# A change to a kernel

A Trainium2 kernel in raw Bass. Each change is traced through the code before it is run; then its result is given, and at the end why.

## The inputs

From the reference program:

~~~python
D_MODEL = 1024
BATCH = 1
SEQ = 256
DEPTH = 1
CHUNK = 64
RET_HEADS = 8
RET_QK_DIM = 64
RET_V_DIM = 128
DSA_HEADS = 8
DSA_HEAD_DIM = 64
DSA_KV_LATENT = 128
IDX_HEADS = 8
IDX_DIM = 64
IDX_TOPK = 256
Q_BLOCK = 128
N_BUCKETS = 32
MAX_DISTANCE = 128
N_GROUPS = 4
EXPERTS_PER_GROUP = 4
N_EXPERTS = N_GROUPS * EXPERTS_PER_GROUP
EXPERT_FF = 256
EXPERT_TOPK = 2
MOE_BLOCK = 4096
ROPE_BASE = 10000.0
NORM_EPS = 1e-6
GN_EPS = 1e-5
IN_SPLITS = (RET_HEADS * RET_QK_DIM, RET_HEADS * RET_QK_DIM, RET_HEADS * RET_V_DIM, RET_HEADS * RET_V_DIM,
             DSA_HEADS * DSA_HEAD_DIM, DSA_KV_LATENT, IDX_HEADS * IDX_DIM, IDX_DIM, IDX_HEADS)
D_IN = sum(IN_SPLITS)
MOBA_HEADS = 8
MOBA_HEAD_DIM = 64
MOBA_WIDTH = MOBA_HEADS * MOBA_HEAD_DIM
MOBA_BLOCK = 256
MOBA_TOPK = 3
MOBA_QCHUNK = 128
HGRN_HEADS = 4
HGRN_KDIM = 128
HGRN_VDIM = 128
HGRN_WIDTH = HGRN_HEADS * HGRN_VDIM
HGRN_CHUNK = 64
LOG_DECAY_MASK = -1e4
EXP_CLIP = 30.0
REL_BUCKETS = 32
REL_MAX_DIST = 2048
def setup_inputs(seed=0):
    out = dict(first_inputs(seed))
    for name, value in second_inputs(seed + 1).items():
        if name != "x":
            out[name + "_2"] = value
    return out
def setup_inputs(seed=0):
    import zlib
    import numpy as np
    out = dict(_drawn_inputs(seed))
    spreads = {}
    factors = {'b_ada': 6.07,
     'norm_mix_g': 3.943,
     'ret_gn_g': 7.783,
     'dsa_kv_norm_g': 8.0,
     'rel_bias': 3.607,
     'b_gate': 8.0,
     'norm_ffn_g': 3.242,
     'b_group_router': 8.0,
     'b_expert_router': 8.0,
     'q_norm_gain_2': 8.0,
     'k_norm_gain_2': 8.0,
     'hgrn_out_gain_2': 4.115,
     'rel_bias_2': 5.686}
    for name, (base, spread) in spreads.items():
        noise = np.random.default_rng([zlib.crc32(name.encode()), seed]).standard_normal(out[name].shape)
        drawn = base * np.exp(spread * noise) if base else spread * noise
        out[name] = jnp.asarray(drawn.astype(out[name].dtype))
    for name, factor in factors.items():
        out[name] = (out[name] * factor).astype(out[name].dtype)
    return out
~~~

## The kernel

This version passes the check below. Parts that the changes do not touch are left out, as marked.

~~~python
import math
from contextlib import ExitStack
import numpy as np
import concourse.bass as bass
from concourse import mybir
F32 = mybir.dt.float32
F32R = mybir.dt.float32r
U8 = mybir.dt.uint8
ALU = mybir.AluOpType
ACT = mybir.ActivationFunctionType
AX = mybir.AxisListType
NRAW = 4
# ... lines 13 to 19 left out
class Queue:
    def __init__(self, eng, sem):
        self.eng, self.sem, self.n, self.seen = eng, sem, 0, {}
    def wait(self, *waits):
        for w in waits:
# ... lines 25 to 29 left out
    def __call__(self, fn, *waits):
        self.wait(*waits)
        fn(self.eng).then_inc(self.sem, 1)
        self.n += 1
        return (self.sem, self.n)
class Land:
    def __init__(self, sem):
        self.sem, self.n = sem, 0
    def __call__(self, q, dst, src, *waits):
        q.wait(*waits)
        q.eng.dma_start(dst, src).then_inc(self.sem, 16)
        self.n += 16
        return (self.sem, self.n)
def program(nc, I, out):
    ctx = ExitStack()
    with ctx:
        def sb(name, shape, dt=F32):
            return ctx.enter_context(nc.sbuf_tensor("s_" + name, shape, dt))
        def sem(name):
            return ctx.enter_context(nc.semaphore("q_" + name))
        def land(name):
            return Land(sem("d_" + name))
        PB = [ctx.enter_context(nc.psum_tensor(f"p_{i}", [128, 512], F32)) for i in range(8)]
        PZ, PT, PM = PB[0:4], PB[4:6], PB[6:8]
# ... lines 54 to 56 left out
        Ah, Al = sb("Ah", [128, 8, 256], F32R), sb("Al", [128, 8, 256], F32R)
        Bh, Bl = sb("Bh", [128, 8, 256], F32R), sb("Bl", [128, 8, 256], F32R)
        Ch, Cl = sb("Ch", [128, 4, 256], F32R), sb("Cl", [128, 4, 256], F32R)
        X = sb("X", [128, 2, 1024])
        ZC01 = sb("ZC", [128, 2048])
        ZC = [ZC01[:, 1024 * j:1024 * j + 1024].rearrange("p (t d) -> p t d", t=2) for j in range(2)]
        GS = sb("GS", [128, 2, 2, 1024])
# ... lines 64 to 69 left out
        YR = sb("YR", [128, 2048])
# ... lines 71 to 79 left out
        mc = sb("mc", [128, 2, 16])
        mcols = sb("mcols", [128, 4, 8])
        ones = sb("ones", [128, 128])
        mhalf = sb("mhalf", [128, 32])
        st = sb("st", [128, 512])
# ... lines 85 to 96 left out
        pe, act, dve = Queue(nc.tensor, sem("pe")), Queue(nc.scalar, sem("act")), Queue(nc.vector, sem("dve"))
        pool, sp = Queue(nc.gpsimd, sem("pool")), Queue(nc.sync, sem("sp"))
# ... lines 99 to 104 left out
        zfree = [[], []]
# ... lines 106 to 113 left out
        lo_pool = [1 << 30]
# ... lines 115 to 125 left out
        def split_more(upto=1 << 30):
            while splitting[0] and count["split"] < min(count["load"], upto):
                i = count["split"]
                if count["hl"] >= count["used"] + NHL:
                    return
                r = raw[:, i % NRAW, :]
                s = count["hl"] % NHL
                count["hl"] += 1
                count["split"] += 1
                a = act(lambda e, s=s, r=r: e.activation(hi[:, s, :], r, ACT.Copy), raw_tok[i], hl_free[s])
                low = pool if i % lo_pool[0] == lo_pool[0] - 1 else dve
                d = low(lambda e, s=s, r=r: e.tensor_tensor(lo[:, s, :], r, hi[:, s, :].bitcast(F32), ALU.subtract), a)
                split_tok[i] = (s, [a, d])
                raw_release(i, d)
# ... lines 140 to 166 left out
        def piece(xh, xl, ks, banks, n, first, last, waits, bank_waits, nk=2):
            while None in [waits[k // 2] for k in ks]:
# ... lines 169 to 172 left out
            ts = []
            for tt in range(2):
# ... lines 175 to 180 left out
                ts.append(pe(run, toks, [waits[k // 2] for k in ks], bank_waits[tt]))
# ... lines 182 to 184 left out
        def chunk(xh, xl, waits, n=512, nk=8, pumps=1):
# ... lines 186 to 188 left out
            for h in range(nk // 2):
                t = piece(xh, xl, range(2 * h, 2 * h + 2), banks, n, h == 0, h == nk // 2 - 1, waits, [zfree[b], zfree[b]])
                pump(pumps)
            return b, banks, t
        def ld_cols(wt, c0, c1, k0, nk=2):
            def parts(r):
                v = r.rearrange("p (k n) -> p k n", k=nk)
                src = wt.rearrange("(k p) n -> p k n", p=128)
                return [(v[:, :, 0:c1 - c0], src[:, k0:k0 + nk, c0:c1])]
# ... lines 198 to 234 left out
        for e in range(17):
            if e < 16:
                loads.extend(w13(e, h) for h in range(4))
            if e:
                loads.extend(one_k(I["w_exp_down"][e - 1], k) for k in range(2))
        loads.extend(one_k(I["w_ple_2"], k) for k in range(2))
# ... lines 241 to 281 left out
        t_mh = pool(lambda e: e.memset(mhalf[:, :], -0.5))
# ... lines 283 to 285 left out
        def load_bias(a, *waits):
            toks = []
            for tt in range(2):
# ... lines 289 to 292 left out
                toks.append(one_land(f"bias{a}{tt}")(pool, dst, src, t_scr, *waits))
# ... lines 294 to 319 left out
        sn_free = [None]
        mod_tok = {}
        cols_of = {0: 0, 1: 0, 2: 1, 3: 1, 6: 2, 7: 2, 8: 3, 9: 3}
        def ada_products(bank, *waits):
            n = ada_n[0]
            ada_n[0] += 1
            for hs in ((0,), (1,)) if n < 4 else ((0, 1),):
                def run(e, hs=hs):
                    for h in hs:
                        w = ada_place(2 * n + h).rearrange("p (k n) -> p k n", k=4)
                        for j in range(4):
                            r = e.matmul(bank[32 * j:32 * j + 32, :], CS[:, 4 * h + j, :], w[:, j, :],
                                         start=h == 0, stop=h == 1, tile_position=(0, 32 * j))
                    return r
                t = pe(run, [ada_tok[2 * n + h] for h in hs], t_cs, *waits)
                for h in hs:
                    ada_done[2 * n + h] = t
                ada_more(8 if n < 4 else 20)
            return n, t
        def ada_sum(n, bank, t, sn, *waits):
            if n < 4:
                tc = dve(lambda e: e.tensor_copy(sn, bank[:, :]), t, *waits)
            else:
                tc = act(lambda e: e.activation(sn, bank[:, :], ACT.Copy), t, *waits)
                mfree[0] = [tc]
                yield
            if n in cols_of:
# ... lines 347 to 350 left out
                tp = pe(run, tc, t_blob, *mfree[1])
                m, c = cols_of[n], 4 * (n % 2)
                t = dve(lambda e: e.tensor_reduce(mcols[:, m, c:c + 4], PM[1][:, :].rearrange("p (j g c) -> p j g c", j=4, g=4)[:, :, :, 0],
                                                  AX.X, ALU.add), tp)
            else:
                G, c = (G1 if n < 6 else G2), 512 * (n % 2)
                tp = pe(lambda e: e.matmul(PM[1][:, :], ones[:, :], sn, start=True, stop=True), tc, t_ones, *mfree[1])
                t = dve(lambda e: e.tensor_tensor(G[:, c:c + 512], PM[1][:, :], G[:, c:c + 512], ALU.add), tp, t_g)
            sn_free[0] = tp
            mfree[1] = [t]
            mod_tok[n] = t
        def ada_steps():
            n, t = ada_products(PM[0], mfree[0])
            yield from ada_sum(n, PM[0], t, SN[:, :], sn_free[0])
# ... lines 365 to 367 left out
        def rstd(dst, ssq, n, count, eps, *waits):
            t = pool(lambda e: e.tensor_scalar(dst, ssq, 1.0 / count, eps, ALU.mult, ALU.add), *waits)
            return pool(lambda e: e.tensor_tensor(dst, dst, mhalf[:, 0:n], ALU.pow), t, t_mh)
        def rms_rows(src, dst, scol, *waits):
            out_t = []
            toks = []
            for tt in range(2):
                toks.append(act(lambda e, tt=tt: e.activation(dst[:, tt, :], src[:, tt, :], ACT.Square,
                                                              accum_out=st[:, scol + tt:scol + tt + 1]), *waits))
            r = rstd(st[:, scol + 2:scol + 4], st[:, scol:scol + 2], 2, 1024.0, 1e-6, toks)
            for tt in range(2):
                out_t.append(dve(lambda e, tt=tt: e.tensor_scalar(dst[:, tt, :], src[:, tt, :],
                                                                  st[:, scol + 2 + tt:scol + 3 + tt], None, ALU.mult), r))
            return out_t
        ti = [0]
        def to_cols(src, K, dh, dl, toks, scale=None, bias=None, full=None, after=(), ks=None):
            got = []
            for k0 in ks or range(0, K, 2):
                b = ti[0] % 2
                ti[0] += 1
                def run(e, k0=k0, b=b):
                    for k in range(2):
                        for tt in range(2):
                            r = e.transpose(PT[b][:, 256 * k + 128 * tt:256 * k + 128 * tt + 128],
                                            src(tt, k0 + k), ident)
                    return r
                t = pe(run, toks, t_blob, *tfree[b])
                p2 = PT[b][:, :].rearrange("p (k t) -> p k t", k=2)
                if scale is None:
                    a = act(lambda e, k0=k0, p2=p2: e.activation(dh[:, k0:k0 + 2, :], p2, ACT.Copy), t, *after)
                    d = dve(lambda e, k0=k0, p2=p2: e.tensor_tensor(dl[:, k0:k0 + 2, :], p2,
                                                                   dh[:, k0:k0 + 2, :].bitcast(F32), ALU.subtract), a)
                    tfree[b] = [a, d]
                    got.append([a, d])
                elif full is None:
                    ds = []
                    for k in range(2):
                        a = act(lambda e, k=k: e.activation(dh[:, k0 + k, :], p2[:, k, :], ACT.Copy,
                                                            scale=scale[:, k0 + k:k0 + k + 1]), t, *after)
                    for k in range(2):
                        d = dve(lambda e, k=k: e.scalar_tensor_tensor(
                            out=dl[:, k0 + k, :], in0=p2[:, k, :], scalar=scale[:, k0 + k:k0 + k + 1],
                            in1=dh[:, k0 + k, :].bitcast(F32), op0=ALU.mult, op1=ALU.subtract), a)
                    tfree[b] = [a, d]
                    got.append([a, d])
                else:
                    ds = []
                    for k in range(2):
                        ds.append(dve(lambda e, k=k, k0=k0, p2=p2: e.tensor_scalar(
                            full[:, k0 + k, :], p2[:, k, :], scale[:, k0 + k:k0 + k + 1], bias[:, k0 + k:k0 + k + 1],
                            ALU.mult, ALU.add), t, *after))
                    tfree[b] = ds
                    a = act(lambda e, k0=k0: e.activation(dh[:, k0:k0 + 2, :], full[:, k0:k0 + 2, :], ACT.Copy), ds, *after)
                    d = dve(lambda e, k0=k0: e.tensor_tensor(dl[:, k0:k0 + 2, :], full[:, k0:k0 + 2, :],
                                                            dh[:, k0:k0 + 2, :].bitcast(F32), ALU.subtract), a)
                    got.append([a, d])
            return got
        def later(got, ks, skip, *args, **kw):
            def steps():
                for _ in range(skip):
                    yield
                for k0 in ks:
                    got[k0 // 2] = to_cols(*args, ks=(k0,), **kw)[0]
                    yield
            bg.insert(0, steps())
        def cols_ahead(*args, **kw):
            got = [*to_cols(*args, ks=(0, 2), **kw), None, None]
            later(got, (4, 6), 0, *args, **kw)
            return got
        def turn(src, dst, toks, after, engine=None, scale=None):
            got = []
            for k0 in range(0, 4, 2):
                b = ti[0] % 2
                ti[0] += 1
                def run(e, k0=k0, b=b):
                    for k in range(2):
                        for tt in range(2):
                            r = e.transpose(PT[b][:, 256 * k + 128 * tt:256 * k + 128 * tt + 128],
                                            src[:, tt, 128 * (k0 + k):128 * (k0 + k) + 128], ident)
# ... lines 447 to 449 left out
                if scale is None:
                    t = act(lambda e, k0=k0, p2=p2: e.activation(dst[:, k0:k0 + 2, :], p2, ACT.Copy), t, *after)
                else:
                    t = dve(lambda e, k0=k0, p2=p2: e.tensor_scalar(dst[:, k0:k0 + 2, :], p2, scale, None, ALU.mult), t, *after)
# ... lines 454 to 456 left out
        def copy_z(banks, dst, t, *after):
            a = act(lambda e: e.activation(dst(0), banks[0][:, :], ACT.Copy), t[0], *after)
            d = dve(lambda e: e.tensor_copy(dst(1), banks[1][:, :]), t[1], *after)
            return [a, d]
        def attend(qT, kT, v, bias, O, t_q, t_k, t_v, t_b, o_after):
            res = tk["attend res"] = []
            l_free, p_free = [], []
            for tt in range(2):
# ... lines 465 to 469 left out
                for g in range(2):
# ... lines 471 to 478 left out
                    for par in range(2):
                        d = dve(lambda e, par=par, g=g, Lv=Lv, bv=bv, ns=ns: e.scalar_tensor_tensor(
                            out=Lv[:, 4 * g + par:4 * g + 4:2, :],
                            in0=PM[par][:, :].rearrange("p (h s) -> p h s", h=2)[:, :, 0:ns], scalar=0.125,
                            in1=bv[:, 4 * g + par:4 * g + 4:2, :], op0=ALU.mult, op1=ALU.add), t, t_b, l_free)
# ... lines 484 to 488 left out
                mx = dve(lambda e, Lv=Lv, tt=tt: e.tensor_reduce(st[:, 32 + 8 * tt:40 + 8 * tt], Lv, AX.X, ALU.max), lt)
                nm = dve(lambda e, tt=tt: e.tensor_scalar(st[:, 48 + 8 * tt:56 + 8 * tt], st[:, 32 + 8 * tt:40 + 8 * tt], -1.0, None, ALU.mult), mx)
                ex = []
                for h in range(8):
                    ex.append(act(lambda e, h=h, Lv=Lv, tt=tt: e.activation(
                        Lv[:, h, :], Lv[:, h, :], ACT.Exp, bias=st[:, 48 + 8 * tt + h:49 + 8 * tt + h],
                        accum_out=st[:, 64 + 8 * tt + h:65 + 8 * tt + h]), nm))
                rc = dve(lambda e, tt=tt: e.reciprocal(st[:, 80 + 8 * tt:88 + 8 * tt], st[:, 64 + 8 * tt:72 + 8 * tt]), ex)
# ... lines 497 to 530 left out
                p_free = [t]
                rb = st[:, 80 + 8 * tt:88 + 8 * tt].unsqueeze(2).broadcast_to([128, 8, 64])
                d = dve(lambda e, tt=tt, rb=rb: e.tensor_tensor(
                    O[:, tt, :].rearrange("p (h d) -> p h d", h=8), PM[0][:, :].rearrange("p (h d) -> p h d", h=8), rb, ALU.mult),
                    t, rc, *o_after)
                mfree[0] = [d]
                res.append(d)
                yield
        XR = YR[:, :].rearrange("p (t d) -> p t d", t=2)
        sns = [L[:, 512 * n:512 * n + 512] for n in range(4)]
        tp = [ada_products(PZ[0])]
        t_x = one_land("x")(sp, X[:, :, :], I["x"][0].rearrange("(t p) d -> p t d", p=128))
        tp.append(ada_products(PZ[1]))
        list(ada_sum(tp[0][0], PZ[0], tp[0][1], sns[0]))
        tp.append(ada_products(PZ[2]))
# ... lines 546 to 555 stand in the diff
        mb = VC[:, 47:79].rearrange("p (m c) -> p m c", m=4)
        t_mb = dve(lambda e: e.tensor_tensor(mcols[:, 0:2, :], mcols[:, 0:2, :], mb[:, 0:2, :], ALU.add), mod_tok[0], mod_tok[1], mod_tok[2], mod_tok[3], t_vc)
# ... lines 558 to 567 stand in the diff
            split_more()
            i, s, toks = take()
            wh, wl = wview(s, 4)
            def run(e, h=h, wh=wh, wl=wl):
                for tt in range(2):
                    for j in range(4):
                        k = 4 * h + j
                        r = mm3(e, banks[tt][:, 0:256], Ah[:, k, tt * 128:tt * 128 + 128], Al[:, k, tt * 128:tt * 128 + 128],
                                wh[:, j, :], wl[:, j, :], h == 0 and j == 0, h == 1 and j == 3)
                return r
            t = pe(run, toks, t_u[2 * h:2 * h + 2], zfree[0])
            used(s, t)
        ada_more(20)
        ak = []
        for tt in range(2):
            ak.append(act(lambda e, tt=tt: e.activation(KV[:, tt, :], banks[tt][:, 0:128], ACT.Square, accum_out=st[:, 4 + tt:5 + tt]), t))
        t_r = rstd(st[:, 6:8], st[:, 4:6], 2, 128.0, 1e-6, ak)
        t_kv, t_ik, t_iw = [], [], []
        for tt in range(2):
# ... lines 587 to 589 left out
            t_kv.append(dve(lambda e, tt=tt: e.tensor_scalar(KV[:, tt, :], banks[tt][:, 0:128], st[:, 6 + tt:7 + tt], None, ALU.mult), t, t_r, ak))
        zfree[0] = [*ak, *t_ik, *t_iw, *t_kv]
# ... lines 592 to 600 left out
        def dsa():
# ... lines 602 to 632 left out
            for tt in (1, 0):
                ns = 128 * (tt + 1)
                for g in range(2):
# ... lines 636 to 643 left out
                    for par in range(2):
                        rv = L[:, 512 * par:512 * par + 512].rearrange("p (h s) -> p h s", h=2)[:, :, 0:ns]
                        a = act(lambda e, par=par, rv=rv, ns=ns: e.activation(
                            rv, PM[par][:, :].rearrange("p (h s) -> p h s", h=2)[:, :, 0:ns], ACT.Relu), t, r_free[par], t_u)
                        mfree[par] = [a]
                        for j in range(2):
# ... lines 650 to 654 left out
                            else:
                                d = dve(lambda e, rv=rv, w=w, j=j, tt=tt, ns=ns: e.scalar_tensor_tensor(
                                    out=sc[:, tt, 0:ns], in0=rv[:, j, :], scalar=w, in1=sc[:, tt, 0:ns],
                                    op0=ALU.mult, op1=ALU.add), a, sc_t[tt])
# ... lines 659 to 668 left out
            for tt in (1, 0):
                ns = 128 * (tt + 1)
                d = dve(lambda e, tt=tt, ns=ns: e.scalar_tensor_tensor(
                    out=W[:, 1, tt, 0:ns], in0=sc[:, tt, 0:ns], scalar=64 ** -0.5 * 8 ** -0.5, in1=adm[:, tt, 0:ns],
                    op0=ALU.mult, op1=ALU.add), sc_t[tt])
                for r in range(8):
                    a, bb = W[:, (r + 1) % 2, tt, 0:ns], W[:, r % 2, tt, 0:ns]
                    d = dve(lambda e, a=a: e.max(st[:, 96:104], a), d)
                    d = dve(lambda e, a=a, bb=bb: e.match_replace(bb, st[:, 96:104], a, TAKEN), d)
# ... lines 678 to 681 left out
                sel_t.append(pool(lambda e, bv=bv, tt=tt, ns=ns: e.tensor_tensor(
                    bv, bv, sc[:, tt, 0:ns].unsqueeze(1).broadcast_to([128, 8, ns]), ALU.add), d, t_bias))
# ... lines 684 to 691 left out
            tk["dsa t_C"] = to_cols(lambda tt, k: DO[:, tt, 128 * k:128 * k + 128], 4, Ch, Cl, t_o)
            yield
        def retention():
# ... lines 695 to 708 left out
            for h2 in range(4):
# ... lines 710 to 735 left out
                for tt in range(2):
                    for j in range(2):
# ... lines 738 to 740 left out
                        s1 = dve(lambda e, c=c, q=q: e.bn_stats(st[:, q:q + 6], PT[0][:, c:c + 128]), t)
                        s2 = dve(lambda e, h=h, tt=tt, q=q: e.bn_aggr(st[:, 256 + 16 * tt + 2 * h:258 + 16 * tt + 2 * h], st[:, q:q + 6]), s1)
# ... lines 743 to 748 left out
            mv = st[:, 256:288].rearrange("p (t h a) -> p t h a", t=2, a=2)
            rs = st[:, 288:304].rearrange("p (t h) -> p t h", t=2)
            t = pool(lambda e: e.tensor_scalar(rs, mv[:, :, :, 1], 1e-5, None, ALU.add), res)
            t = pool(lambda e: e.tensor_tensor(rs, rs, mhalf[:, 0:16].rearrange("p (t h) -> p t h", t=2), ALU.pow), t, t_mh)
# ... lines 753 to 765 left out
            for k0 in range(0, 8, 2):
                t_B.extend(to_cols(lambda tt, k: YO[:, tt, 128 * k:128 * k + 128], 8, Bh, Bl, t_y, g_ret, ks=(k0,)))
# ... lines 768 to 773 left out
        for j, name in enumerate(first_block):
            b, banks, t = chunk(Ah, Al, t_u)
            lo_pool[0] = 2
            if name in ("iq", "dq"):
                z = ZC[0] if name == "iq" else ZC[1]
                ready[name] = copy_z(banks, lambda tt: z[:, tt, :], t)
                zfree[b] = ready[name]
            elif name in ("rq", "rk"):
# ... lines 782 to 791 left out
                for tt in range(2):
# ... lines 793 to 798 left out
                    for a in range(2):
                        ss = rope_s[:, tt, 32 * a:32 * a + 32].unsqueeze(1).broadcast_to([128, 8, 32])
                        ds.append(dve(lambda e, p=p, tmp=tmp, ss=ss, a=a: e.tensor_tensor(tmp[:, :, a, :], p[:, :, 1 - a, :], ss, ALU.mult),
                                      t, t_u, free_zc.get(tt)))
                    d = pool(lambda e, zz=zz, tmp=tmp: e.tensor_tensor(zz, zz, tmp, ALU.add), d0, ds)
                    free_zc[tt] = d
                    got.append(d)
                    zfree[b] = [*zfree[b], d0, *ds] if tt else [d0, *ds]
                ready[name] = got
            elif name in ("rv0", "rv1"):
                c = 512 * (name == "rv1")
                ready[name] = copy_z(banks, lambda tt: RV[:, tt, c:c + 512], t, t_u)
                zfree[b] = ready[name]
            else:
# ... lines 813 to 817 left out
                zfree[b] = fr
            if ada_n[0] < 10:
                ada_chunk()
        def gate(w, n, b, banks, t, bias):
            fr = []
            for tt in range(2):
                z = GS[:, w, tt, 512 * n:512 * n + 512]
                if bias:
                    d = dve(lambda e, tt=tt, z=z: e.tensor_tensor(z, banks[tt][:, :], z, ALU.add), t, t_gs)
                    a = act(lambda e, z=z: e.activation(z, z, ACT.Sigmoid), d)
                else:
                    d = a = act(lambda e, tt=tt, z=z: e.activation(z, banks[tt][:, :], ACT.Sigmoid), t, t_Bm, tk["hgrn qk"])
                fr.append(d)
                t_gate[(w, tt, n)] = a
            zfree[b] = fr
        def branch(w, n, b, banks, t):
            fr = []
            for tt in range(2):
# ... lines 836 to 838 left out
                if w == 0:
                    m = GS[:, 1, tt, 512 * n:512 * n + 512]
                    d = (pool if tt else dve)(lambda e, z=z, m=m: e.tensor_tensor(m, m, z, ALU.add), d, m_tok[(tt, n)])
                m_tok[(tt, n)] = d
            zfree[b] = fr
        t_gs = [one_land(f"gs{tt}{w}")(pool, GS[:, w, tt, :], I["b_gate"][:, 1024 * w:1024 * w + 1024].broadcast_to([128, 1024]),
                                       ada_done[18], ada_done[19]) for w in range(2) for tt in range(2)]
        t_gate, m_tok = {}, {}
        M = GS[:, 1, :, :]
        for w in range(2):
            for n in range(2):
                gate(w, n, *chunk(Ah, Al, t_u), True)
        while "dsa t_C" not in tk:
            pump()
        for n in range(2):
            branch(1, n, *chunk(Ch, Cl, tk["dsa t_C"], nk=4))
        finish()
        ada_after[20], ada_after[21], ada_after[22], ada_after[23] = t_y, (pe.sem, pe.n), tk["retention res"], tk["retention res"]
        ada_more(24)
# ... lines 858 to 864 stand in the diff
        def add_to_x(n, toks):
            return [(pool if tt else dve)(lambda e, tt=tt: e.tensor_tensor(
                X[:, tt, 512 * n:512 * n + 512], X[:, tt, 512 * n:512 * n + 512], ZC[n][:, tt, :], ALU.add), toks[tt]) for tt in range(2)]
        def squares(src, junk, n, c, *waits):
            return [act(lambda e, tt=tt: e.activation(junk[:, tt, 512 * n:512 * n + 512], src[:, tt, 512 * n:512 * n + 512], ACT.Square,
                                                      accum_out=st[:, c + 2 * n + tt:c + 2 * n + tt + 1]), *waits) for tt in range(2)]
        X2 = PP[:, :].rearrange("p (t d) -> p t d", t=2)
        t_h, t_sq = [], []
        for n in range(2):
            b, banks, t = chunk(Ah, Al, t_Bm)
            zfree[b] = gained(G1, n, banks, t, mod_tok[4], mod_tok[5], tk["retention turned"], t_xr)
            got = add_to_x(n, zfree[b])
            t_h += got
            if n:
                list(ada_steps())
            t_sq += squares(X, X2, n, 480, got, tk["retention res"])
        list(ada_steps())
        t = pool(lambda e: e.tensor_tensor(st[:, 8:10], st[:, 480:482], st[:, 482:484], ALU.add), t_sq)
        r = rstd(st[:, 10:12], st[:, 8:10], 2, 1024.0, 1e-6, t)
        t_x2 = [dve(lambda e, tt=tt: e.tensor_scalar(X2[:, tt, :], X[:, tt, :], st[:, 10 + tt:11 + tt], None, ALU.mult), r) for tt in range(2)]
        t_mb = dve(lambda e: e.tensor_tensor(mcols[:, 2:4, :], mcols[:, 2:4, :], mb[:, 2:4, :], ALU.add), mod_tok[6], mod_tok[7], mod_tok[8], mod_tok[9])
        t_m2 = dve(lambda e: e.scalar_tensor_tensor(out=mc[:, 0, 8:16], in0=mcols[:, 3, :], scalar=1.0, in1=g_ffn,
                                                    op0=ALU.add, op1=ALU.mult), t_mb, t_vc)
        uF2 = YR[:, :].rearrange("p (k t) -> p k t", k=8)
        t_u2 = cols_ahead(lambda tt, k: X2[:, tt, 128 * k:128 * k + 128], 8, Bh, Bl, t_x2, mc[:, 0, 8:16], mcols[:, 2, :], uF2,
                       after=[t_m2, t_mb, (pe.sem, pe.n)])
        def router():
# ... lines 892 to 897 left out
            t_rl = dve(lambda e: e.tensor_tensor(rl[:, :, :], PM[0][:, 0:64].rearrange("p (t n) -> p t n", t=2)[:, :, 0:20],
                                                 RB[:, :].unsqueeze(1).broadcast_to([128, 2, 20]), ALU.add), t, t_rb)
            mfree[0] = [t_rl]
            def v2(c, n):
                return st[:, c:c + 2 * n].rearrange("p (t n) -> p t n", t=2)
            def bc(a, n):
                return a.broadcast_to([128, 2, n])
            def first_max(val, n, rev, c, *waits):
                m, k, km, o = v2(c, 1), v2(c + 2, n), v2(c + 2 + 2 * n, 1), v2(c + 4 + 2 * n, n)
                d0 = dve(lambda e: e.tensor_reduce(m, val, AX.X, ALU.max), *waits)
                d = dve(lambda e: e.tensor_tensor(k, val, bc(m, n), ALU.is_equal), d0)
                d = dve(lambda e: e.tensor_tensor(k, k, rev.unsqueeze(1).broadcast_to([128, 2, n]), ALU.mult), d)
                d = dve(lambda e: e.tensor_reduce(km, k, AX.X, ALU.max), d)
# ... lines 911 to 917 left out
            dgs = dve(lambda e: e.tensor_reduce(gs, ge, AX.X, ALU.add), a1)
            big = v2(340, 4)
            d = dve(lambda e: e.tensor_scalar(big, go, 1e30, -1e30, ALU.mult, ALU.add), d)
            em = v2(348, 16)
            d = dve(lambda e: e.tensor_tensor(em.rearrange("p t (g j) -> p t g j", g=4), el.rearrange("p t (g j) -> p t g j", g=4),
                                              big.unsqueeze(3).broadcast_to([128, 2, 4, 4]), ALU.add), d)
            m1, o1, d = first_max(em, 16, rev16, 380, d)
            em2 = v2(448, 16)
            d = dve(lambda e: e.scalar_tensor_tensor(out=em2, in0=o1, scalar=TAKEN, in1=em, op0=ALU.mult, op1=ALU.add), d)
# ... lines 927 to 931 left out
            d = dve(lambda e: e.tensor_reduce(m2, em2, AX.X, ALU.max), t_em2, tk["retention res"])
            d = dve(lambda e: e.tensor_tensor(k2, em2, bc(m2, 16), ALU.is_equal), d)
            d = dve(lambda e: e.tensor_tensor(k2, k2, rev16.unsqueeze(1).broadcast_to([128, 2, 16]), ALU.mult), d)
            d = dve(lambda e: e.tensor_reduce(km2, k2, AX.X, ALU.max), d)
# ... lines 936 to 939 left out
            d = dve(lambda e: e.scalar_tensor_tensor(out=dn, in0=ev, scalar=1.0, in1=gs, op0=ALU.add, op1=ALU.mult), a, dgs)
            d = dve(lambda e: e.reciprocal(wv, dn), d)
            d = dve(lambda e: e.tensor_tensor(o2, o2, bc(ev, 16), ALU.mult), d)
            d = dve(lambda e: e.tensor_tensor(o2, o2, o1, ALU.add), d)
            t_gates = dve(lambda e: e.tensor_tensor(gates[:, :, :], o2, bc(wv, 16), ALU.mult), d)
            return t_gates
        yz = [*zfree[0], *zfree[1]]
        hid_free, c_free = [tk["dsa t_C"], tk["dsa t_C"]], [[], []]
# ... lines 948 to 950 left out
        def up(e_, ts_before):
            got = None
            banks = PM if e_ else PZ[0:2]
            for h in range(4):
                if e_ and h == 1:
                    got = turn_hid((e_ - 1) % 2, ts_before)
                t = piece(Bh, Bl, range(2 * h, 2 * h + 2), banks, 512, h == 0, h == 3, t_u2, mfree if e_ else [zfree[0], zfree[0]])
                pump()
                if e_ == 0 and h == 2:
                    t_gates.append(router())
            hb = e_ % 2
            ts = []
            for tt in range(2):
                a = act(lambda e, tt=tt: e.activation(sg[:, tt, :], banks[tt][:, 0:256], ACT.Silu), t[tt], sg_free[tt])
                d = dve(lambda e, tt=tt: e.scalar_tensor_tensor(
                    out=hid[:, hb, tt, :], in0=banks[tt][:, 256:512], scalar=gates[:, tt, e_:e_ + 1], in1=sg[:, tt, :],
                    op0=ALU.mult, op1=ALU.mult), a, t[tt], t_gates, hid_free[hb])
                sg_free[tt] = d
                if e_:
                    mfree[tt] = [a, d]
                else:
                    yz.extend([a, d])
                ts.append(d)
            return ts, got
        def turn_hid(hb, ts):
            ch, cl = Ch[:, 2 * hb:2 * hb + 2, :], Cl[:, 2 * hb:2 * hb + 2, :]
# ... lines 977 to 983 stand in the diff
                def run(e, k=k, s=s):
                    for tt in range(2):
                        for n in range(2):
                            r = mm3(e, PZ[2 * tt + n][:, :], xh[:, k, 128 * tt:128 * tt + 128], xl[:, k, 128 * tt:128 * tt + 128],
                                    hi[:, s, 512 * n:512 * n + 512], lo[:, s, 512 * n:512 * n + 512], first and k == 0, last and k == 1)
# ... lines 989 to 999 stand in the diff
        t_p = one_land("p")(sp, pr, I["p_2"][0, 0].rearrange("(t p) d -> p t d", p=128), t_h, ada_done[21])
        t_mf = one_land("masks")(sp, G1[:, :], I["masks"], t_h)
# ... lines 1002 to 1015 stand in the diff
        t_gy = [gained(G2, n, [PZ[n], PZ[2 + n]], t, mod_tok[10], mod_tok[11]) for n in range(2)]
        zfree[0] = zfree[1] = [*t_gy[0], *t_gy[1]]
        for n in range(2):
            got = add_to_x(n, t_gy[n])
            t_h += got
            hg = []
            for tt in range(2):
                c = slice(512 * n, 512 * n + 512)
                hg.append((pool if tt else dve)(lambda e, tt=tt, c=c: e.tensor_tensor(
                    X3[:, tt, c], X[:, tt, c], BI[:, 1024:2048][:, c], ALU.mult), got, t_fg, t_u2))
                t_hg[tt].append(hg[tt])
            t_sq += [dve(lambda e, tt=tt, c=c: e.scalar_tensor_tensor(
                out=X4[:, tt, c], in0=X[:, tt, c], scalar=1.0, in1=X[:, tt, c], op0=ALU.mult, op1=ALU.mult,
# ... lines 1029 to 1047 stand in the diff
        t_xf = [act(lambda e, tt=tt: e.activation(X[:, tt, :], X3[:, tt, :], ACT.Copy, scale=st[:, 500 + tt:501 + tt]), r1, t_hg[tt], t_sq, t_h)
                for tt in range(2)]
        def hgrn():
            fA, S = L[:, 0:1024].rearrange("p (h t) -> p h t", h=4), L[:, 1024:2048].rearrange("p (h t) -> p h t", h=4)
            qks = [(PP[:, 0:1024].rearrange("p (h t) -> p h t", h=4), PP[:, 1024:2048].rearrange("p (h t) -> p h t", h=4)),
                   tuple(GS[:, 0, j, :].rearrange("p (h t) -> p h t", h=4) for j in range(2))]
            SC = BI[:, 0:1536].rearrange("p (a h t) -> p a h t", a=3, h=4)
            while "bf" not in ready:
                yield
            tq, tkey, tf = [], [], []
            for nm, z, q in (("bq", ZC[0], tq), ("bf", ZC[1], tkey)):
                for k0 in range(0, 4, 2):
                    b = ti[0] % 2
                    ti[0] += 1
                    def run(e, k0=k0, b=b, z=z):
                        for k in range(2):
                            for tt in range(2):
                                r = e.transpose(PT[b][:, 256 * k + 128 * tt:256 * k + 128 * tt + 128],
                                                z[:, tt, 128 * (k0 + k):128 * (k0 + k) + 128], ident)
# ... lines 1067 to 1069 left out
                    if nm == "bq":
                        a = act(lambda e, k0=k0, p2=p2: e.activation(T1[:, k0:k0 + 2, :], p2, ACT.Silu), t, t_gates)
                        tq.append(a)
                        tfree[b] = [a]
                    else:
                        a = act(lambda e, k0=k0, p2=p2: e.activation(T2[:, k0:k0 + 2, :], p2, ACT.Sigmoid, scale=-1.0), t)
                        a2 = act(lambda e, k0=k0, p2=p2: e.activation(fA[:, k0:k0 + 2, :], p2, ACT.Sigmoid), t, t_x4)
# ... lines 1077 to 1084 left out
            def scaled(lv):
                qs, ks = qks[lv % 2]
                d = dve(lambda e: e.tensor_tensor(qs, T1[:, :, :], fA, ALU.mult), tq, t_A, qk_free[lv % 2], t_x4, t_u3)
                g = pool(lambda e: e.tensor_tensor(ks, T2[:, :, :], S, ALU.mult), tkey, t_Sl, qk_free[lv % 2], t_x4, t_u3)
                return qs, ks, [d, g]
# ... lines 1090 to 1136 left out
            for tt in range(2):
# ... lines 1138 to 1150 left out
                d = dve(lambda e, tt=tt, sq=sq: e.tensor_reduce(st[:, 20 + 4 * tt:24 + 4 * tt], sq.rearrange("p (h d) -> p h d", h=4), AX.X, ALU.add), a)
                r = rstd(st[:, 104 + 4 * tt:108 + 4 * tt], st[:, 20 + 4 * tt:24 + 4 * tt], 4, 128.0, 1e-6, d)
                yield
                d = dve(lambda e, tt=tt, yb=yb: e.tensor_tensor(
                    yb.rearrange("p (h d) -> p h d", h=4), PM[tt][:, :].rearrange("p (h d) -> p h d", h=4),
                    st[:, 104 + 4 * tt:108 + 4 * tt].unsqueeze(2).broadcast_to([128, 4, 128]), ALU.mult), r, t, t_u3)
# ... lines 1157 to 1164 left out
            t_yb.extend(to_cols(lambda tt, k: YB[:, tt, 128 * k:128 * k + 128], 4, Bh[:, 4:8, :], Bl[:, 4:8, :], t, g_hg, after=[t_u3]))
            yield
        def moba():
# ... lines 1168 to 1185 left out
            t_ya.extend(to_cols(lambda tt, k: sgw[:, tt, 128 * k:128 * k + 128], 4, Bh[:, 0:4, :], Bl[:, 0:4, :], t, after=[t_u3]))
# ... lines 1187 to 1193 left out
        lo_pool[0] = 1 << 30
        zcl = [None, None]
        def normed(name, z, got, t_z):
            yield
            c = {"aq": 112, "ak": 32}[name] + 200
            ready[name] = [dve(lambda e, tt=tt: e.tensor_tensor(
                z[:, tt, :].rearrange("p (h d) -> p h d", h=8), z[:, tt, :].rearrange("p (h d) -> p h d", h=8),
                st[:, c + 8 * tt:c + 8 * tt + 8].unsqueeze(2).broadcast_to([128, 8, 64]), ALU.mult), *got[tt], t_z) for tt in range(2)]
        t_silu, t_yb, t_ya = {}, [], []
        names = ["bq", "bf", "bi", "aq", "ak", "bg", "av", "ag", "ga0", "ga1", "gb0", "gb1"]
        for name in names:
            b, banks, t = chunk(Ah, Al, t_u3)
            if name in ("bq", "bf", "bi", "av"):
                z = {"bq": ZC[0], "bf": ZC[1], "bi": BV, "av": AV}[name]
                ready[name] = copy_z(banks, lambda tt: z[:, tt, :], t, t_h, t_x4, t_masks)
                zfree[b] = ready[name]
            elif name in ("bg", "ag"):
# ... lines 1211 to 1213 left out
                zfree[b] = t_silu[name]
            elif name in ("aq", "ak"):
# ... lines 1216 to 1218 left out
                zfree[b] = t_z = copy_z(banks, lambda tt: z[:, tt, :], t, tk["hgrn turned"])
                got = []
                for tt in range(2):
# ... lines 1222 to 1224 left out
                    d = dve(lambda e, sq=sq, c0=c0: e.tensor_reduce(st[:, c0:c0 + 8], sq.rearrange("p (h d) -> p h d", h=8), AX.X, ALU.add), a)
                    zcl[tt] = d
                    r = rstd(st[:, c0 + 200:c0 + 208], st[:, c0:c0 + 8], 8, 64.0, 1e-6, d)
                    got.append((r, a))
                bg.insert(0, normed(name, z, got, t_z))
            else:
                while "hgrn qk" not in tk:
                    pump()
                gate(0 if name[1] == "a" else 1, int(name[2]), b, banks, t, False)
        while len(t_yb) < 2:
            pump()
        for n in range(2):
            branch(1, n, *chunk(Bh[:, 4:8, :], Bl[:, 4:8, :], t_yb, nk=4))
        finish()
# ... lines 1239 to 1245 stand in the diff
        for n in range(2):
            b, banks, t = chunk(Ah, Al, t_Bm)
# ... lines 1248 to 1254 stand in the diff
        for n in range(2):
            b, banks, t = chunk(Bh, Bl, t_hT)
            fr = []
            for tt in range(2):
                z = ZC[n][:, tt, :]
                xs = X[:, tt, 512 * n:512 * n + 512]
                a = act(lambda e, tt=tt, z=z: e.activation(z, banks[tt][:, :], ACT.Sigmoid), t, zc_free[n])
                fr.append(a)
                d = dve(lambda e, tt=tt, z=z, n=n: e.tensor_tensor(z, z, PL[tt][n], ALU.mult), a, t_pl[(tt, n)])
                d = dve(lambda e, z=z, xs=xs: e.tensor_tensor(xs, xs, z, ALU.add), d, t_hT)
                t_out.append(o_land[2 * n + tt](sp, ov[:, tt, 512 * n:512 * n + 512], xs, d))
            zfree[b] = fr
        sp.wait(t_out)
def constants():
    p = np.arange(128)
# ... lines 1270 to 1331 left out
~~~

## The check

Each version is built for the chip and then run in the instruction-level simulator with its race detector on. The run must end, and the outputs must be finite and agree with the reference within bounds. A version can fail by a data race, a semaphore race, a deadlock, NaN or inf, wrong values, a read of memory that it has not written, or a refusal by the build. The simulator fills memory that was never written with NaN and refuses most reads of bytes that still belong to an earlier tile.

## Change 1, to the kernel above

~~~diff
--- before.py
+++ after.py
@@ -546,10 +546,10 @@
         list(ada_sum(tp[1][0], PZ[1], tp[1][1], sns[1]))
         t_xr = rms_rows(X, XR, 0, t_x)
         list(ada_sum(tp[2][0], PZ[2], tp[2][1], sns[2]))
-        tp.append(ada_products(PZ[3]))
         t = pe(lambda e: e.transpose(PT[1][:, 0:71], VR[0:71, :], ident[0:71, 0:71]), t_vr)
         t_vc = dve(lambda e: e.tensor_copy(VC[:, 8:79], PT[1][:, 0:71]), t)
         tfree[1] = [t_vc]
+        tp.append(ada_products(PZ[3]))
         list(ada_sum(tp[3][0], PZ[3], tp[3][1], sns[3]))
         zfree[0] = zfree[1] = [mod_tok[3]]
         load_more()
@@ -558,10 +558,12 @@
         t_m = dve(lambda e: e.scalar_tensor_tensor(out=mc[:, 0, 0:8], in0=mcols[:, 1, :], scalar=1.0, in1=g_mix,
                                                    op0=ALU.add, op1=ALU.mult), t_mb, t_vc)
         splitting[0] = True
-        split_more(2)
         uF = L[:, :].rearrange("p (k t) -> p k t", k=8)
-        t_u = to_cols(lambda tt, k: XR[:, tt, 128 * k:128 * k + 128], 8, Ah, Al, t_xr, mc[:, 0, 0:8], mcols[:, 0, :], uF,
-                      after=[t_m, t_mb, sn_free[0]])
+        t_u = []
+        for k0 in range(0, 8, 2):
+            t_u += to_cols(lambda tt, k: XR[:, tt, 128 * k:128 * k + 128], 8, Ah, Al, t_xr, mc[:, 0, 0:8], mcols[:, 0, :], uF,
+                           after=[t_m, t_mb, sn_free[0]], ks=(k0,))
+            split_more(k0 // 2)
         banks = PZ[0:2]
         zi[0] = 1
         for h in range(2):
@@ -858,7 +860,7 @@
         t_Bm = [None] * 4
         for n in range(2):
             branch(0, n, *chunk(Bh, Bl, t_B))
-            later(t_Bm, (4 * n, 4 * n + 2), 1, lambda tt, k: M[:, tt, 128 * k:128 * k + 128], 8, Ah, Al, [m_tok[(0, n)], m_tok[(1, n)]])
+            later(t_Bm, (4 * n, 4 * n + 2), 1 - n, lambda tt, k: M[:, tt, 128 * k:128 * k + 128], 8, Ah, Al, [m_tok[(0, n)], m_tok[(1, n)]])
         def gained(gain, n, banks, t, *waits):
             return [dve(lambda e, tt=tt: e.tensor_tensor(ZC[n][:, tt, :], gain[:, 512 * n:512 * n + 512], banks[tt][:, :], ALU.mult), t, *waits)
                     for tt in range(2)]
@@ -977,7 +979,7 @@
             got = to_cols(lambda tt, k: hid[:, hb, tt, 128 * k:128 * k + 128], 2, ch, cl, ts, after=c_free[hb])
             hid_free[hb] = got
             return got
-        def rows_piece(xh, xl, waits, bank_waits, first, last):
+        def rows_piece(xh, xl, waits, bank_waits, first, last, between=None):
             for k in range(2):
                 split_more()
                 i, s, toks = take()
@@ -989,11 +991,13 @@
                     return r
                 t = pe(run, toks, waits, *bank_waits)
                 used(s, t)
+                if between and k == 0:
+                    between()
             return t
-        def down(e_, got):
+        def down(e_, got, between=None):
             hb = e_ % 2
             ch, cl = Ch[:, 2 * hb:2 * hb + 2, :], Cl[:, 2 * hb:2 * hb + 2, :]
-            t = rows_piece(ch, cl, got, yz if e_ == 0 else [], e_ == 0, e_ == 15)
+            t = rows_piece(ch, cl, got, yz if e_ == 0 else [], e_ == 0, e_ == 15, between)
             c_free[hb] = [t]
             return t
         pr = L[:, 0:512].rearrange("p (t d) -> p t d", t=2)
@@ -1002,14 +1006,16 @@
         t_fg = one_land("fg")(sp, BI[:, 1024:2048], I["norm_final_g"].rearrange("(a n) -> a n", a=1).broadcast_to([128, 1024]), ada_done[23])
         ts = up(0, None)[0]
         t_masks = dve(lambda e: e.tensor_copy(masks[:, :, :], G1[:, :].rearrange("p (l t) -> p l t", l=8)), t_mf)
-        for e_ in range(16):
-            if e_ < 15:
-                ts, got = up(e_ + 1, ts)
-            else:
-                t_pT = to_cols(lambda tt, k: pr[:, tt, 128 * k:128 * k + 128], 2, Ch, Cl, t_p, after=c_free[0])
-                got = turn_hid(1, ts)
-                lo_pool[0] = 1 << 30
-            t = down(e_, got)
+        last = []
+        def turn_last():
+            last.extend(turn_hid(1, ts))
+            t_pT.extend(to_cols(lambda tt, k: pr[:, tt, 128 * k:128 * k + 128], 2, Ch, Cl, t_p, after=[(pe.sem, pe.n)]))
+            lo_pool[0] = 1 << 30
+        t_pT = []
+        for e_ in range(15):
+            ts, got = up(e_ + 1, ts)
+            down(e_, got, turn_last if e_ == 14 else None)
+        t = down(15, last)
         X3 = PP[:, :].rearrange("p (t d) -> p t d", t=2)
         X4 = YR[:, :].rearrange("p (t d) -> p t d", t=2)
         t_h, t_sq, t_hg = [], [], [[], []]
@@ -1029,19 +1035,19 @@
                 accum_out=st[:, 488 + 2 * n + tt:489 + 2 * n + tt]), got, t_gates) for tt in range(2)]
             t_sq += squares(X3, L[:, :].rearrange("p (t d) -> p t d", t=2), n, 492, hg, t_pT)
         PL = [[G2[:, 0:512], G2[:, 512:1024]], [SN[:, :], sg[:, :, :].rearrange("p a b -> p (a b)")]]
-        t = rows_piece(Ch, Cl, [t_pT], [*zfree[0], *zfree[1]], True, True)
+        t = rows_piece(Ch, Cl, t_pT, [*zfree[0], *zfree[1]], True, True)
         t_pl = {}
         for tt in range(2):
             for n in range(2):
                 t_pl[(tt, n)] = act(lambda e, tt=tt, n=n: e.activation(PL[tt][n], PZ[2 * tt + n][:, :], ACT.Copy), t, t_h, sg_free)
         zfree[0] = zfree[1] = list(t_pl.values())
         v = st[:, 488:496].rearrange("p (s n t) -> p s n t", s=2, n=2)
-        t = pool(lambda e: e.tensor_tensor(st[:, 496:500].rearrange("p (s t) -> p s t", s=2), v[:, :, 0, :], v[:, :, 1, :], ALU.add), t_sq)
-        r1 = rstd(st[:, 500:502], st[:, 496:498], 2, 1024.0, 1e-6, t)
-        t = pool(lambda e: e.tensor_tensor(st[:, 498:500], st[:, 498:500], st[:, 500:502], ALU.mult), r1)
-        t = pool(lambda e: e.tensor_tensor(st[:, 498:500], st[:, 498:500], st[:, 500:502], ALU.mult), t)
-        t = rstd(st[:, 504:506], st[:, 498:500], 2, 1024.0, 1e-6, t)
-        r2 = pool(lambda e: e.tensor_tensor(st[:, 506:508], st[:, 504:506], st[:, 500:502], ALU.mult), t)
+        ts = pool(lambda e: e.tensor_tensor(st[:, 496:500].rearrange("p (s t) -> p s t", s=2), v[:, :, 0, :], v[:, :, 1, :], ALU.add), t_sq)
+        t = pool(lambda e: e.tensor_scalar(st[:, 502:504], st[:, 496:498], 1e-6 / 1024.0, 1e-12, ALU.mult, ALU.add), ts)
+        t2 = pool(lambda e: e.tensor_scalar(st[:, 504:506], st[:, 498:500], 1.0 / 1024.0, None, ALU.mult), ts)
+        t = pool(lambda e: e.tensor_tensor(st[:, 504:506], st[:, 504:506], st[:, 502:504], ALU.add), t, t2)
+        r2 = pool(lambda e: e.tensor_tensor(st[:, 506:508], st[:, 504:506], mhalf[:, 0:2], ALU.pow), t, t_mh)
+        r1 = rstd(st[:, 500:502], st[:, 496:498], 2, 1024.0, 1e-6, ts)
         t_x4 = [dve(lambda e, tt=tt: e.tensor_scalar(X4[:, tt, :], X3[:, tt, :], st[:, 506 + tt:507 + tt], None, ALU.mult), r2, t_hg[tt])
                 for tt in range(2)]
         t_u3 = cols_ahead(lambda tt, k: X4[:, tt, 128 * k:128 * k + 128], 8, Ah, Al, t_x4, g_in2, after=[(pe.sem, pe.n), t_vc])
@@ -1239,7 +1245,7 @@
         t_Bm = [None] * 4
         for n in range(2):
             branch(0, n, *chunk(Bh[:, 0:4, :], Bl[:, 0:4, :], t_ya, nk=4))
-            later(t_Bm, (4 * n, 4 * n + 2), 1, lambda tt, k: M[:, tt, 128 * k:128 * k + 128], 8, Ah, Al, [m_tok[(0, n)], m_tok[(1, n)]],
+            later(t_Bm, (4 * n, 4 * n + 2), 1 - n, lambda tt, k: M[:, tt, 128 * k:128 * k + 128], 8, Ah, Al, [m_tok[(0, n)], m_tok[(1, n)]],
                   after=[(pe.sem, pe.n)])
         zc_free = [tk["moba turned"], tk["moba turned"]]
         t_h, t_hT = [], [None] * 4
@@ -1248,7 +1254,7 @@
             got = [dve(lambda e, tt=tt: e.tensor_tensor(X[:, tt, 512 * n:512 * n + 512], X[:, tt, 512 * n:512 * n + 512], banks[tt][:, :], ALU.add), t, t_xf)
                    for tt in range(2)]
             zfree[b] = got
-            later(t_hT, (4 * n, 4 * n + 2), 1, lambda tt, k: X[:, tt, 128 * k:128 * k + 128], 8, Bh, Bl, got)
+            later(t_hT, (4 * n, 4 * n + 2), 1 - n, lambda tt, k: X[:, tt, 128 * k:128 * k + 128], 8, Bh, Bl, got)
         o_land = [land(f"out{n}") for n in range(4)]
         t_out = []
         ov = out[0].rearrange("(t p) d -> p t d", p=128)
~~~

### Trace

1. The diff in order.
   - `ada_products(PZ[3])` moves behind the VR transpose into PT[1] and the copy to VC.
   - The first `to_cols` into Ah/Al becomes four calls with `ks=(k0,)`, each followed by `split_more(k0 // 2)`, in place of one `split_more(2)`.
   - Three `later` calls change their skip from 1 to `1 - n` (M into Ah/Al twice, X into Bh/Bl once).
   - `rows_piece` and `down` gain `between`, called after the k == 0 matmuls.
   - The expert loop is restructured: `turn_last` runs as `between` inside `down(14, ...)`, turning hid for expert 15 and pr into Ch/Cl; then comes `down(15, last)`.
   - The PLE piece waits on the list `t_pT`.
   - The statistics in st columns 496 to 508 are computed by another formula.

2. VR transpose. Does it lose its wait on `ident`, loaded under t_blob? The transpose names only t_vr. `ada_sum(tp[0]...)` has n = 0, which is in `cols_of`, and issued `pe(run, tc, t_blob, ...)` earlier on the same queue. The PE queue has therefore already waited for t_blob. PZ[3] is still written before `ada_sum(tp[3]...)`, which waits on that product's token. Closed.

3. First `to_cols` loop, k0 = 0, 2, 4, 6. Each call returns one entry, so t_u has four, and `t_u[2 * h:2 * h + 2]` gives entries 0,1 and 2,3. `split_more` receives 0, 1, 2, 3: it adds nothing, then at most one split each time, three in all. Those splits wait on raw_tok and hl_free only, and the bound `count["hl"] >= count["used"] + NHL` returns rather than blocks. Each call keeps `after=[t_m, t_mb, sn_free[0]]`, so the writes of uF over L come after the PE reads of sns[3]; MATMULs complete in order by the Trainium skill's page on TensorE. No fault appears here.

4. `later` with skip 0 for n = 1. Can k0 = 4 be written to Ah while an earlier reader is open? The transposes wait on m_tok[(0,1)] and m_tok[(1,1)], which follow the branch(0, 1) chunk on PE, issued after the gate chunks that read Ah. The ACT copy waits for the transposes. For t_hT, `got` waits for the Ah chunk, which is issued after the last branch read of Bh. Can a consumer meet None? `piece` loops on `while None in [waits[k // 2] for k in ks]`, pumping until it is filled. In the second block, chunks with nk=4 pump twice, so the n = 0 steps may still hold k0 = 2 when the n = 1 steps go in front; the same loop covers this. The body of `pump` is left out, but nothing printed breaks.

5. Statistics. v sums s = 0 (X squares) to 496:498 and s = 1 (weighted squares) to 498:500. Old result: r1 · (s2·r1²/1024 + 1e-6)^-½ with r1² = 1/(s1/1024 + 1e-6). New result: (s2/1024 + 1e-6·s1/1024 + 1e-12)^-½. Multiplying the old bracket by 1/r1² gives the same expression. Columns 502:504 and 504:506 are written before they are read, with t and t2 both waited on; 506:508 waits t and t_mh. r1 waits ts, and t_xf waits r1. The formula is equal.

6. Expert loop, first and middle trips. e_ = 0: up(1), then down(0) on Ch[:, 0:2]. e_ = 7: up(8), down(7) on Ch[:, 2:4]. `between` is None, so these trips match the old ones. `got` comes from `turn_hid` inside up.

7. Last trip, e_ = 14. up(15, ts) turns hid 14 into Ch[:, 0:2] and Cl[:, 0:2], and returns ts of expert 15. `down(14, got, turn_last)` has hb = 0, so `ch, cl = Ch[:, 2 * hb:2 * hb + 2, :], ...` is Ch[:, 0:2]. rows_piece k = 0 issues matmuls reading `xh[:, 0, ...]`; `used(s, t)` follows; then turn_last runs, with the k = 1 matmuls not yet issued.

8. First half of turn_last. `turn_hid(1, ts)` reads hid[:, 1] and writes Ch[:, 2:4] after c_free[1], the token of down(13). The variable ts is that of up(15), bound before the call. Its slots are disjoint from Ch[:, 0:2]. This half is sound.

9. Second half: `to_cols(lambda ..., 2, Ch, Cl, t_p, after=[(pe.sem, pe.n)])`. K = 2 gives k0 = 0 only, with scale None. ACT writes `dh[:, 0:2, :]`, that is Ch[:, 0:2, :], and DVE writes Cl[:, 0:2, :]. Does `after` cover the remaining reader? pe.n is taken when the argument is evaluated: it covers the k = 0 matmuls of down(14) and the turn_hid transposes. The k = 1 matmuls are issued after turn_last returns and get a higher count. The ACT copy also waits for t, the pr transposes, which again come before k = 1. No wait holds the writes until the k = 1 reads of Ch[:, 1] and Cl[:, 1] end. The old code used c_free[0], set after the whole of down(14).

10. Could the reader instead be ordered after the writes? The k = 1 call is `pe(run, toks, waits, *bank_waits)`. waits is `got`, the tokens of the turn of hid 14, older than the pr copy. bank_waits is empty for e_ = 14. toks are the split tokens of that weight slot. Only a split issued after turn_last on ACT would place the read behind the pr copy; even then it would read pr data in place of hid, giving wrong sums. With split_more called ahead of each take and a ring of NHL slots, the k = 1 slot would have been split before turn_last, in step 7's split_more at the latest if the ring holds two. NHL and the load run-ahead are in left-out lines.

11. Timing of the collision. PE runs the pr transposes, then goes on to the k = 1 matmuls of both token tiles and both column halves. As soon as the transposes signal, ACT may write Ch[:, 0:2] and DVE later Cl[:, 0:2], while PE reads Ch[:, 1] and Cl[:, 1]. The engines are separate streams, ordered only by semaphores, as the Trainium skill's overview of the chip says. The write and the read share bytes and lack an ordering wait.

12. Remaining places. down(15, last) has hb = 1 and waits on `last`, filled during down(14). The PLE piece reads Ch[:, 0:2] with all of t_pT as waits. `squares` over L waits t_pT, after the pr transposes. All are ordered.

13. Weighing. Steps 2 to 6 and 12 yield nothing. Steps 9 to 11 give an overwrite of Ch/Cl[:, 0:2] unordered with the second half of down(14). The race detector should report this first; wrong values are the second possibility, if left-out split timing happens to order the pair. The forecast is a data race.

Verdict before the run: it fails with a data race (chance of passing: 4 in 100).

### Result

The version failed with a data race.

~~~text
RaceCondition: Single-core race (core 0)
WRITE(s_Ch) without proper synchronization with prior op READ(s_Ch) which is PE instruction #2436, but this WRITE is only synchronized with PE instructions through #2431.
Prior Instruction I-5313 :  PE Matmult out=[dt.float32@p_1_set:[[512, 128], [1, 512]]] in=[dt.float32r@s_lo_set+3584:[[4096, 128], [1, 512]], dt.float32r@s_Ch_set+256:[[1024, 128], [1, 128]]] start_tensor_calc=False stop_tensor_calc=False tile_size=(128, 128) tile_position=(0, 0) 
Current Instruction I-5298 : ACT Activation wait:S[q_pe]>=397 out=[dt.float32r@s_Ch_set:[[1024, 128], [1, 512]]] in=[dt.float32@p_5_set:[[512, 128], [1, 512]], 0, 1, 0] func=ActivationFunctionType.Copy  update:S[q_act]++1
~~~

## Trying a fix

Step 9 found this fault. The message's READ is `s_Ch_set+256`, Ch[:, 1], of the k = 1 matmuls into p_1 (PE #2436). The ACT copy writes Ch[:, 0:2] knowing PE only through #2431. The pr copy must wait for `c_free[0]` set by down(14).

~~~diff
--- before.py
+++ after.py
@@ -1010,5 +1010,4 @@
         def turn_last():
             last.extend(turn_hid(1, ts))
-            t_pT.extend(to_cols(lambda tt, k: pr[:, tt, 128 * k:128 * k + 128], 2, Ch, Cl, t_p, after=[(pe.sem, pe.n)]))
             lo_pool[0] = 1 << 30
         t_pT = []
@@ -1016,4 +1015,5 @@
             ts, got = up(e_ + 1, ts)
             down(e_, got, turn_last if e_ == 14 else None)
+        t_pT.extend(to_cols(lambda tt, k: pr[:, tt, 128 * k:128 * k + 128], 2, Ch, Cl, t_p, after=c_free[0]))
         t = down(15, last)
         X3 = PP[:, :].rearrange("p (t d) -> p t d", t=2)
~~~

The pr turn now follows all of down(14), so `c_free[0]` holds the k = 1 token and both Ch and Cl writes wait for it. The early turn of hid 15 stays inside down(14). No deadlock appears: the k = 1 splits are queued before this copy. down(15) reads the other half of Ch. The remaining risk is a second fault behind the first, in the changed `later` skips or statistics, where none was found. Chance of passing: 90 in 100.

The patched version passed the check.

The run confirms that the reported race is gone and no second fault shows in the simulator; the patched version was not run on a chip. It cures the fault: `c_free[0]` is the token of the last reader, so no needless wait is added. It gives up turning pr inside `turn_last`; the early turn of hid 15 stays. Placing the pr turn after `down(15, last)` would also do. The untouched hunks passed together, none tested alone.

## Why change 1 failed

The rule that decides the case, from the code and the message: bytes that one compute engine reads may be rewritten by another only by a write that is ordered after all those reads, by a wait that covers them or through a chain of waits, and a snapshot of `pe.n` covers only what is already issued. Before the change, the pr turn came after the whole of `down(14, got)` and waited on `c_free[0]`.

A chip could give wrong sums: the engines run independent streams ordered only by semaphores, as the Trainium skill's overview states. Expert 14's second half could multiply pr data (not run).

The trace in hindsight. The forecast was right, and by the true cause. Step 9 decided it, and step 10 ruled out `waits` and `bank_waits` as protection. Step 10 rested in part on left-out lines, since NHL and the load run-ahead are not printed. The message settles that doubt: it reports the write as unordered with the k = 1 read. The patched version keeps the other edits, so the places weighed in steps 2 to 6 and 12 gave no failure in the simulator, including step 4, where the body of `pump` is not printed.

To carry over. When work is moved into a callback between two pieces of one consumer, check each buffer it rewrites against the pieces not yet issued. A wait built from the queue's current count, such as `(pe.sem, pe.n)`, does not cover them.
